# A change to a kernel

A Trainium2 kernel in raw Bass for eight cores. Each change is traced through the code before it is run; then its result is given, and at the end why.

## The inputs

From the reference program:

~~~python
D_MODEL = 1024
BATCH = 8
SEQ = 8192
DEPTH = 2
DEC_BATCH = 32
DEC_SEQ = 64
PAST_LEN = 4096
CHUNK = 64
MLP_CHUNK = 128
HEAD_DIM = 64
D_A = 512
N_HEADS_A = D_A // HEAD_DIM
D_B = 256
POOL_WINDOWS = (2, 4, 8, 16)
N_POOL_GROUPS = len(POOL_WINDOWS)
POOL_GROUP_DIM = D_B // N_POOL_GROUPS
POOL_STATE = max(POOL_WINDOWS) - 1
D_C = 256
N_HEADS_C = D_C // HEAD_DIM
CONV_W = 3
D_MIX = D_A + D_B + D_C
D_IN = 2 * D_A + D_B + 3 * D_C
D_FF = -(-8 * D_MODEL // (3 * 256)) * 256
ALPHA = (2 * DEPTH) ** 0.25
BETA = (8 * DEPTH) ** -0.25
LN_EPS = 1e-5
kernel_name = 'hybrid_stream_gmlp_pool_shortconv_step'
def setup_inputs(seed: int = 0) -> dict:
    key = jax.random.key(seed)
    ks = jax.random.split(key, 24)
    f32 = jnp.float32
    nrm = lambda k, shp, sc: jax.random.normal(k, shp, f32) * sc
    return {
        'x_prompt': nrm(ks[0], (BATCH, SEQ, D_MODEL), 1.0),
        'x_sample': nrm(ks[1], (DEC_BATCH, DEC_SEQ, D_MODEL), 1.0),
        'state_pool': nrm(ks[2], (DEPTH, DEC_BATCH, POOL_STATE, D_B), 1.0),
        'state_conv': nrm(ks[3], (DEPTH, DEC_BATCH, CONV_W - 1, D_C), 1.0),
        'ln_mix_g': 1.0 + nrm(ks[4], (DEPTH, D_MODEL), 0.02),
        'ln_mix_b': nrm(ks[5], (DEPTH, D_MODEL), 0.02),
        'w_in': nrm(ks[6], (DEPTH, D_MODEL, D_IN), D_MODEL ** -0.5),
        'v_norm_g': 1.0 + nrm(ks[7], (DEPTH, D_A), 0.02),
        'v_norm_b': nrm(ks[8], (DEPTH, D_A), 0.02),
        'w_spatial': nrm(ks[9], (DEPTH, N_HEADS_A, MLP_CHUNK, MLP_CHUNK), MLP_CHUNK ** -0.5),
        'b_spatial': 1.0 + nrm(ks[10], (DEPTH, N_HEADS_A, MLP_CHUNK), 0.02),
        'w_pool': nrm(ks[11], (DEPTH, N_POOL_GROUPS, POOL_GROUP_DIM, POOL_GROUP_DIM), POOL_GROUP_DIM ** -0.5),
        'pool_scale': 1.0 + nrm(ks[12], (DEPTH, D_B), 0.1),
        'conv_w': nrm(ks[13], (DEPTH, CONV_W, D_C), CONV_W ** -0.5),
        'w_out': nrm(ks[14], (DEPTH, D_MIX, D_MODEL), BETA * D_MIX ** -0.5),
        'ln_ffn_g': 1.0 + nrm(ks[15], (DEPTH, D_MODEL), 0.02),
        'ln_ffn_b': nrm(ks[16], (DEPTH, D_MODEL), 0.02),
        'w_gate': nrm(ks[17], (DEPTH, D_MODEL, D_FF), D_MODEL ** -0.5),
        'w_up': nrm(ks[18], (DEPTH, D_MODEL, D_FF), D_MODEL ** -0.5),
        'w_down': nrm(ks[19], (DEPTH, D_FF, D_MODEL), BETA * D_FF ** -0.5),
    }
~~~

## The kernel

This version passes the check below. Parts that the changes do not touch are left out, as marked.

~~~python
import contextlib
import math
import numpy as np
import concourse.bass as bass
import concourse.mybir as mybir
from concourse.bass_utils import run_bass_kernel_spmd
F32 = mybir.dt.float32
BF16 = mybir.dt.bfloat16
AF = mybir.ActivationFunctionType
ALU = mybir.AluOpType
D = 1024
DFF = 2816
NFC = 22
ALPHA = float(4 ** 0.25)
# ... lines 15 to 22 stand in the diff
        self.eng = eng
        self.fn = fn
        self.deps = []
# ... lines 26 to 29 left out
class Sched:
# ... lines 31 to 37 left out
    def add(self, eng, fn, reads=(), writes=(), dma_chan=None):
# ... lines 39 to 47 left out
        for k in reads:
            st = res.get(k)
            if st is None:
                st = res[k] = [{}, {}]
            for o in st[0].values():
                dep(o, True)
        for k in writes:
            st = res.get(k)
            if st is None:
                st = res[k] = [{}, {}]
# ... lines 58 to 64 left out
        for k in writes:
            st = res[k]
# ... lines 67 to 118 left out
    def emit(self, final_wait_eng="sp"):
# ... lines 120 to 133 left out
        with contextlib.ExitStack() as st:
            esem = {e: st.enter_context(nc.semaphore("s_" + e)) for e in self.ENGS}
            csem = {}
            for i, c in enumerate(chans):
                csem[c] = st.enter_context(nc.semaphore("c%d" % i))
# ... lines 139 to 143 left out
            def make(e):
                def body(eng):
                    for op in self.ops[e]:
                        todo = op.waits
                        for key, val in todo[:-1]:
                            eng.wait_ge(semof(key), val)
# ... lines 150 to 154 left out
                        elif op.sig > 0:
                            inst.then_inc(esem[op.eng], 1)
                    if e == final_wait_eng:
                        for c in chans:
                            eng.wait_ge(csem[c], 16 * self.chan_count[c])
# ... lines 160 to 163 left out
MAXC = 10
TW = MAXC * 128
def make_blocks():
    blocks = []
    for bi in range(8):
        subs = []
# ... lines 170 to 176 left out
def build():
    nc = bass.Bass("TRN2", target_bir_lowering=False)
    NP = 8192
    def din(name, shape):
        return nc.dram_tensor(name, shape, F32, kind="ExternalInput").ap()
    def dout(name, shape):
        return nc.dram_tensor(name, shape, F32, kind="ExternalOutput").ap()
    xp = din("xp", [NP, D])
    xs = din("xs", [256, D])
    spool = din("spool", [2, 60, 256])
    sconv = din("sconv", [2, 8, 256])
# ... lines 188 to 204 stand in the diff
    o_pool_s = dout("o_pool_s", [2, 60, 256])
    o_conv_p = dout("o_conv_p", [2, 2, 256])
    o_conv_s = dout("o_conv_s", [2, 8, 256])
    o_v = dout("o_v", [2, 256, 512])
    wbf = nc.dram_tensor("wbf", [2, NUNIT, 128, 2048], BF16).ap()
    sb = nc.alloc_sbuf_tensor
    ring = sb("ring", [128, NSLOT, 2048], BF16)
    xres = sb("xres", [128, MAXC, D], F32)
    xbf = sb("xbf", [128, 4, D], BF16)
    xT = sb("xT", [128, 8, TW], BF16)
    hid = sb("hid", [128, NFC * TW], BF16)
    sscr = sb("sscr", [128, 2, 512], F32)
    lng = sb("lng", [128, D], F32); lnbt = sb("lnbt", [128, D], F32)
    wsT = sb("wsT", [128, 32, 128], BF16)
    wpbd = sb("wpbd", [128, 4, 128], BF16)
    bmat = sb("bmat", [128, 8, 128], F32)
    idf = sb("idf", [128, 128], F32)
    idb = sb("idb", [128, 128], BF16)
    smalls = sb("smalls", [128, 240], F32)
    so = [0]
    def small(*shape):
        n = math.prod(shape)
        o = so[0]
        so[0] += n
        t = smalls[:, o:o + n]
        if len(shape) == 2:
            t = t.rearrange("p (a b) -> p a b", a=shape[0])
# ... lines 232 to 245 stand in the diff
    stin = sb("stin", [64, 2, 256], F32)
    ps = nc.alloc_psum_tensor("ps", [128, 8, 512], F32)
    SC0 = 12 * TW
    scr = hid[:, SC0:NFC * TW].bitcast(F32)
    def carve(o, w):
        return scr[:, o:o + w]
    xbuf = carve(0, 1056).rearrange("p (j t) -> p j t", j=2)
    pscr = carve(1056, 1056).rearrange("p (j t) -> p j t", j=2)
    zbuf = carve(2112, 1032).rearrange("p (j t) -> p j t", j=2)
    ybuf = carve(3144, 1024).rearrange("p (j t) -> p j t", j=2)
# ... lines 256 to 266 left out
    def cat(j, a, b):
        return hid[:, j * TW + a:j * TW + b]
    def hidv(f, a, b):
        return hid[:, f * TW + a:f * TW + b]
    def vn(c):
        return hid[:, 8 * TW + c * 512:8 * TW + (c + 1) * 512]
    def hid_alias(f):
# ... lines 274 to 278 left out
        lo, hi = (f - 12) * TW // 2, (f - 11) * TW // 2
        out = []
        for a, b, ks in SCK:
            if a < hi and b > lo:
                out += ks
# ... lines 284 to 290 stand in the diff
    def tick(tags=None, all_=False):
        i = 0
        while i < len(later):
            due, fn, tag = later[i]
            if all_ or due <= st["t"] or (tags is not None and tag in tags):
# ... lines 296 to 302 left out
    def alloc1():
        b = st["pb"] % 8
        st["pb"] += 1
        return b
    def alloc2():
        if st["pb"] % 2:
            st["pb"] += 1
        b = st["pb"] % 8
        st["pb"] += 2
        return b
    def PS(b):
# ... lines 314 to 364 stand in the diff
            emit_cast_load(n)
# ... lines 366 to 381 stand in the diff
        assert m == st["ld"], (m, st["ld"])
        if m < len(seq):
            emit_load(m)
        st["ld"] += 1
    def dram_rows(sub, c):
        src, dst = (xp, yp) if sub["kind"] == "p" else (xs, ys)
        r = sub["row"] + c * 128
# ... lines 389 to 397 stand in the diff
        st["xb"] += 1
        if s_ in held:
            tick(tags=[("xT", held[s_])])
        held[s_] = cc
        return s_
# ... lines 403 to 410 left out
    def fetch_one():
        sub, c, cc = fetch["list"][fetch["i"]]
        fetch["i"] += 1
        s_ = xslot(cc)
        src, _ = dram_rows(sub, c)
# ... lines 416 to 423 left out
    def need_xT(ccs):
        for cc in ccs:
            tick(tags=[("xT", cc)])
    def pdma(fn, reads=(), writes=()):
        ch = st["io"]
        st["io"] += 1
        return S.add("sp", fn, reads=list(reads), writes=list(writes), dma_chan=("pr", ch))
    pdma(lambda e: e.dma_start(out=idf[:], in_=ident), writes=["idf"])
    first = chunks_of(0)
    def cast_chunk(cc, lag):
        s_ = xslot(cc)
# ... lines 435 to 453 stand in the diff
    for n in range(12, NSLOT):
        emit_load(n)
# ... lines 456 to 464 stand in the diff
        S.add("sp", lambda e: e.dma_start(out=vng, in_=v_norm_g[l:l + 1, :].broadcast_to([128, 512])),
              writes=[("pscr", 0), ("pscr", 1)], dma_chan="pvg")
        S.add("sp", lambda e: e.dma_start(out=vnb, in_=v_norm_b[l:l + 1, :].broadcast_to([128, 512])),
              writes=[("pscr", 0), ("pscr", 1)], dma_chan="pvb")
    def load_ln(g, b, l):
        S.add("sp", lambda e: e.dma_start(out=lng[:], in_=g[l:l + 1, :].broadcast_to([128, D])),
# ... lines 471 to 538 stand in the diff
        lastsub = subs[-1]
        final = (bi == len(blocks) - 1 and l == 1)
        nxt_l = 1 - l
        def R(n):
# ... lines 543 to 549 stand in the diff
                                                          in1=vrs[:, cc - 1:cc + 1], op0=ALU.mult, op1=ALU.mult),
                  reads=[("vmv", cc - 1), ("vmv", cc), ("vrs", cc)], writes=[("vnm", cc)])
            for q in (c - 1, c):
                qq = sub["c0"] + q
                S.add("act", lambda e, qq=qq, b=banks[q]: e.activation(out=vn(qq), in_=ps[:, b, :], func=AF.Identity,
                                                                       scale=vrs[:, qq:qq + 1], bias=vnm[:, qq:qq + 1]),
                      reads=[PS(banks[q]), ("vrs", cc), ("vnm", cc)], writes=[("vn", qq)])
                if sub["kind"] == "s":
                    VG = [("pscr", 0), ("pscr", 1)]
                    S.add("dve", lambda e, q=q, qq=qq, b=banks[q]: e.scalar_tensor_tensor(
                        out=sscr[:, q % 2, :], in0=ps[:, b, :], scalar=vmv[:, qq, 0:1], in1=vng, op0=ALU.subtract, op1=ALU.mult),
                        reads=[("vmv", qq)] + VG, writes=[("sscr", q % 2), PS(banks[q])])
                    S.add("dve", lambda e, q=q, qq=qq: e.scalar_tensor_tensor(
                        out=vout[:, q, :], in0=sscr[:, q % 2, :], scalar=vrs[:, qq:qq + 1], in1=vnb, op0=ALU.mult, op1=ALU.add),
# ... lines 564 to 571 stand in the diff
                cc = sub["c0"] + c
                tick()
                need_xT([cc])
                b = banks[c] = alloc1()
                for kc in range(8):
# ... lines 577 to 583 stand in the diff
                if c % 2 == 0:
                    if pend is not None:
                        v_apply(sub, pend, banks)
                        pend = None
                    continue
# ... lines 589 to 594 left out
            v_apply(sub, pend, banks)
            if sample:
# ... lines 597 to 604 stand in the diff
            T = nch * 128
            t0 = c0 * 128
            nseg, seglen = (4, 64) if sample else (1, 512)
            var = 1 if sample else 0
            LP, LC = nseg * (15 + seglen), nseg * (2 + seglen)
            xk = [("xT", c0 + c) for c in range(nch)]
            lastu = sub is lastsub
# ... lines 612 to 615 left out
            def xb_valid(j):
                return xb_seg(j)[:, :, 15:]
            def z_valid(j, off=2):
                return z_seg(j)[:, :, off:off + seglen]
            def seg(ap2d):
# ... lines 621 to 655 stand in the diff
                    S.add("pe", lambda e, j=j, b=b: e.matmul(ps[:, b, 0:60], lhsT=stin[0:60, 0, j * 128:(j + 1) * 128], rhs=idf[0:60, 0:60],
                                                             start=True, stop=True),
                          reads=["stin", "idf"], writes=[PS(b)])
                    S.add("act", lambda e, j=j, b=b: e.copy(out=xb_seg(j)[:, :, 0:15], in_=ps[:, b, 0:60].rearrange("p (s q) -> p s q", s=4)),
                          reads=[PS(b)], writes=[("xbuf", j)])
                    b = alloc1()
                    S.add("pe", lambda e, j=j, b=b: e.matmul(ps[:, b, 0:8], lhsT=stin[0:8, 1, j * 128:(j + 1) * 128], rhs=idf[0:8, 0:8],
                                                             start=True, stop=True),
# ... lines 664 to 671 stand in the diff
            B = pscr[:, 1, :]
            AK, BK = ("pscr", 0), ("pscr", 1)
            def add(o, ok, a0, a1, ak):
                S.add("dve", lambda e: e.tensor_tensor(out=o, in0=a0, in1=a1, op=ALU.add), reads=ak, writes=[ok])
# ... lines 676 to 689 left out
            def pool0():
                X, XK = xbuf[:, 0, :], ("xbuf", 0)
                add(A[:, 1:LP], AK, X[:, 1:LP], X[:, 0:LP - 1], [XK])
                mac(B[:, 3:LP], BK, A[:, 1:LP - 2], msk[:, 0:1], A[:, 3:LP], [AK, "cst"])
                pool_diff(0)
            def pool1a():
                X, XK = xbuf[:, 1, :], ("xbuf", 1)
                add(A[:, 1:LP], AK, X[:, 1:LP], X[:, 0:LP - 1], [XK])
                add(B[:, 3:LP], BK, A[:, 3:LP], A[:, 1:LP - 2], [AK])
                add(A[:, 7:LP], AK, B[:, 7:LP], B[:, 3:LP - 4], [BK])
# ... lines 700 to 725 stand in the diff
                for j in range(2):
                    S.add("act", lambda e, j=j: e.copy(out=tl[:, j, 0:m1].rearrange("p (s q) -> p s q", s=nseg), in_=xb_seg(j)[:, :, seglen:seglen + 15]),
                          reads=[("xbuf", j)], writes=["tl"])
                    S.add("act", lambda e, j=j: e.copy(out=tl[:, j, 60:60 + m2].rearrange("p (s q) -> p s q", s=nseg), in_=z_seg(j)[:, :, seglen:seglen + 2]),
                          reads=[("zbuf", j)], writes=["tl"])
            def spatial(j):
                bz = alloc1()
# ... lines 733 to 741 left out
                nb = T // seglen if sample else nch
                wb = seglen if sample else 128
                S.add("dve", lambda e: e.scalar_tensor_tensor(
# ... lines 745 to 763 stand in the diff
                      reads=[("diff", j), "wpbd"], writes=[PS(b)])
# ... lines 765 to 777 stand in the diff
                    for j in range(2):
                        S.add("pe", lambda e, j=j, b=b, o=o, m=m: e.matmul(ps[0:m, b, j * 128:(j + 1) * 128], lhsT=tl[:, j, o:o + m], rhs=idf[:, :],
                                                                           start=True, stop=True),
                              reads=["tl", "idf"], writes=[PS(b)])
# ... lines 782 to 805 left out
        def stage_b(sub, c, cc, make_bf, store, lag):
            XK = ("xres", cc)
            S.add("dve", lambda e: e.scalar_tensor_tensor(out=xres[:, cc, :], in0=xres[:, cc, :], scalar=lneg[:, cc:cc + 1], in1=lng[:],
                                                          op0=ALU.add, op1=ALU.mult),
                  reads=[XK, ("lneg", cc), "lng"], writes=[XK])
            S.add("dve", lambda e: e.scalar_tensor_tensor(out=xres[:, cc, :], in0=xres[:, cc, :], scalar=lrs[:, cc:cc + 1], in1=lnbt[:],
                                                          op0=ALU.mult, op1=ALU.add),
                  reads=[XK, ("lrs", cc), "lnbt"], writes=[XK])
            if make_bf:
                s_ = xslot(cc)
                S.add("act", lambda e: e.copy(out=xbf[:, s_, :], in_=xres[:, cc, :]), reads=[XK], writes=[("xbf", s_)])
                after(lag, lambda: transpose_chunk(cc, s_), ("xT", cc))
            if store:
                dst = dram_rows(sub, c)[1]
                S.add("pool", lambda e: e.dma_start(out=dst, in_=xres[:, cc, :]), reads=[XK], dma_chan=("ys", cc))
                if bi + 1 < len(blocks):
                    for nsub, nc_, ncc in chunks_of(bi + 1):
                        if ncc == cc:
                            after(12.0, lambda a=(nsub, nc_, ncc): load_xres(*a))
        def proj_mm(sub, cc, un0, nk, src, src_key, last):
            tick()
            pb = alloc2()
            for k in range(nk):
                w = R(un0 + k // 2).rearrange("p (k n) -> p k n", k=2)[:, k % 2, :]
                for hf in range(2):
                    S.add("pe", lambda e, k=k, hf=hf, w=w: e.matmul(ps[:, pb + hf, :], lhsT=src(k, cc * 128, (cc + 1) * 128),
                                                                    rhs=w[:, hf * 512:(hf + 1) * 512], start=(k == 0), stop=(k == nk - 1)),
                          reads=[(src_key, k, sub["si"])] + RK(un0 + k // 2), writes=[PS(pb), PS(pb + 1)])
                    mm_time(512)
                if last and k % 2 == 1:
                    done(base + un0 + k // 2)
            return pb
# ... lines 838 to 849 stand in the diff
            stage_b(sub, c, cc, l == 0, l == 1, 9.0)
        def gu_block(sub, g, fi, nf):
            f = 4 * g + fi
            t0 = sub["c0"] * 128
            T = sub["nch"] * 128
            t1 = t0 + T
            si = sub["si"]
            xk = [("xT", sub["c0"] + c) for c in range(sub["nch"])]
            banks = []
            for wi in range(2):
                tick()
                b = alloc1()
                banks.append(b)
                for kc in range(8):
                    nk = 2 if nf == 4 else 4
                    un = U_GU0 + 4 * g + kc // nk
                    w = R(un)[:, wi * 1024:(wi + 1) * 1024].rearrange("p (k n) -> p k n", k=nk)[:, kc % nk, fi * 128:(fi + 1) * 128]
# ... lines 867 to 873 stand in the diff
                  reads=[PS(banks[1]), ("sscr", f % 2)], writes=[("hid", f, si)] + hid_alias(f))
        for sub in subs:
            if sub["kind"] == "s":
                load_vn(l)
            v_stage(sub)
# ... lines 879 to 903 stand in the diff
            for j in range(nu):
                done(base + U_GU0 + 4 * g + j)
            if g == 3 and l == 1 and bi + 1 < len(blocks):
                fetch["list"], fetch["i"] = chunks_of(bi + 1), 0
# ... lines 908 to 911 left out
        for i, (sub, c, cc) in enumerate(chs):
# ... lines 913 to 915 left out
    for bi in range(len(blocks)):
# ... lines 917 to 919 left out
    with nc.allow_non_contiguous_dma(reason="tiny per-partition parameter loads"):
        S.emit(final_wait_eng="sp")
    return nc
def _consts():
    cst = np.zeros((128, 34), np.float32)
    p = np.arange(128)
    up = (p >= 64)
    win = np.zeros((128, 2), np.float32)
    win[:, 0] = np.where(up, 4, 2)
    win[:, 1] = np.where(up, 16, 8)
    cst[:, 0:2] = 1.0 / win
    cst[:, 2:4] = up[:, None].astype(np.float32)
    for j in range(2):
# ... lines 933 to 945 stand in the diff
    for i in range(n_cores):
        m = dict(shared)
        m["xp"] = np.ascontiguousarray(xp[i])
        m["xs"] = np.ascontiguousarray(xs[4 * i:4 * i + 4].reshape(256, D))
# ... lines 950 to 961 left out
    return tuple(np.ascontiguousarray(a.astype(np.float32)) for a in (y_p, y_s, pp, pss, cp, cs, vs))
# ... lines 963 to 967 left out
~~~

## The check

Each version is built for the chip and then run in the instruction-level simulator with its race detector on. The run must end, and the outputs must be finite and agree with the reference within bounds. A version can fail by a data race, a semaphore race, a deadlock, NaN or inf, wrong values, a read of memory that it has not written, or a refusal by the build. The simulator fills memory that was never written with NaN and refuses most reads of bytes that still belong to an earlier tile.

## Change 1, to the kernel above

~~~diff
--- before.py
+++ after.py
@@ -15,8 +15,9 @@
 EPS = 1e-5
 NSLOT = 14
 NUNIT = 45
-U_V0, U_V1, U_XB, U_GC, U_H, U_U01, U_U23, U_GB, U_OUT0, U_GU0, U_DN0 = 0, 1, 2, 3, 4, 5, 6, 7, 8, 12, 34
+U_V, U_G, U_X, U_U, U_OUT0, U_GU0, U_DN0 = 0, 2, 4, 6, 8, 12, 34
 N_CORES = 8
+NCST = 66
 class _Op:
     __slots__ = ("eng", "fn", "deps", "is_dma", "chan", "sig", "idx", "waits", "vc")
     def __init__(self, eng, fn, is_dma, chan):
@@ -188,17 +189,12 @@
     ln_mix_g = din("ln_mix_g", [2, D]); ln_mix_b = din("ln_mix_b", [2, D])
     ln_ffn_g = din("ln_ffn_g", [2, D]); ln_ffn_b = din("ln_ffn_b", [2, D])
     v_norm_g = din("v_norm_g", [2, 512]); v_norm_b = din("v_norm_b", [2, 512])
-    w_in = din("w_in", [2, D, 2048])
-    w_spatial = din("w_spatial", [2, 8, 128, 128])
+    wun = din("wun", [2, NUNIT, 128, 2048])
+    wspT = din("wspT", [128, 2, 8, 128])
     b_spatial = din("b_spatial", [2, 8, 128])
     w_pool = din("w_pool", [2, 4, 64, 64])
-    pool_scale = din("pool_scale", [2, 256])
-    conv_w = din("conv_w", [2, 3, 256])
-    w_out = din("w_out", [2, D, D])
-    w_gate = din("w_gate", [2, D, DFF]); w_up = din("w_up", [2, D, DFF])
-    w_down = din("w_down", [2, DFF, D])
     ident = din("ident", [128, 128])
-    cst = din("cst", [128, 34])
+    cst = din("cst", [128, NCST])
     yp = dout("yp", [NP, D])
     ys = dout("ys", [256, D])
     o_pool_p = dout("o_pool_p", [2, 15, 256])
@@ -232,14 +228,14 @@
         elif len(shape) == 3:
             t = t.rearrange("p (a b c) -> p a b c", a=shape[0], b=shape[1])
         return t
-    cst_sb = small(34)
-    pscale = small(2, 2)
-    cw = small(2, 2, 3)
+    cst_sb = small(NCST)
+    pscale = cst_sb[:, 34:38].rearrange("p (l j) -> p l j", l=2)
+    cw = cst_sb[:, 38:50].rearrange("p (l j k) -> p l j k", l=2, j=2)
+    vgT = cst_sb[:, 50:58].rearrange("p (l j) -> p l j", l=2)
+    vbT = cst_sb[:, 58:66].rearrange("p (l j) -> p l j", l=2)
     mhalf = small(2)
     ptail = small(2, 2, 15)
     ctail = small(2, 2, 2)
-    vgT = small(2, 4)
-    vbT = small(2, 4)
     vst = small(2, 6)
     vmv = small(MAXC, 2)
     vrs, vnm, lsum, lneg, lsq, lrs = [small(MAXC) for _ in range(6)]
@@ -284,7 +280,7 @@
         return out
     HID_SCR = [("hid", f, s) for f in range(12, NFC) for s in range(3)]
     S = Sched(nc)
-    st = {"pb": 0, "ld": 0, "io": 0, "t": 0.0, "xb": 0}
+    st = {"pb": 0, "ld": 0, "io": 0, "t": 0.0, "xb": 0, "wb": False}
     later = []
     def after(us, fn, tag=None):
         later.append([st["t"] + us * 1000.0, fn, tag])
@@ -314,51 +310,12 @@
         return ("ps", b)
     def psb(b):
         return ps[:, b, :].bitcast(BF16).rearrange("p (k n) -> p k n", k=8)
-    UL = [("in", 512, 0, 4), ("in", 512, 4, 4)]
-    for c0 in (1024, 1536, 1792, 0, 256, 1280):
-        UL.append(("inF", c0))
-    for j in range(4):
-        UL.append(("out", j))
-    for g in range(5):
-        for j in range(4):
-            UL.append(("gu", g, j))
-    for j in range(2):
-        UL.append(("gu", 5, j))
-    for j in range(11):
-        UL.append(("down", j))
-    assert len(UL) == NUNIT
     blocks = make_blocks()
     seq = [(bi, l, ui) for bi in range(len(blocks)) for l in range(2) for ui in range(NUNIT)]
     def emit_cast_load(n):
         _, l, ui = seq[n]
         s_ = n % NSLOT
-        dst = ring[:, s_, :]
-        k = UL[ui]
-        jobs = []
-        if k[0] == "in":
-            _, c0, kc0, nk = k
-            src = w_in[l, kc0 * 128:(kc0 + nk) * 128, c0:c0 + 512].rearrange("(k p) n -> p k n", p=128)
-            jobs.append((dst.rearrange("p (k n) -> p k n", k=nk), src))
-        elif k[0] == "inF":
-            c0 = k[1]
-            src = w_in[l, :, c0:c0 + 256].rearrange("(k p) n -> p k n", p=128)
-            jobs.append((dst.rearrange("p (k n) -> p k n", k=8), src))
-        elif k[0] == "gu":
-            _, g, j = k
-            nf, nk = (4, 2) if g < 5 else (2, 4)
-            f0 = 4 * g
-            for wi, wsrc in enumerate((w_gate, w_up)):
-                src = wsrc[l, j * nk * 128:(j + 1) * nk * 128, f0 * 128:(f0 + nf) * 128].rearrange("(k p) n -> p k n", p=128)
-                jobs.append((dst[:, wi * 1024:(wi + 1) * 1024].rearrange("p (k n) -> p k n", k=nk), src))
-        else:
-            w = w_out if k[0] == "out" else w_down
-            j = k[1]
-            src = w[l, j * 256:(j + 1) * 256, :].rearrange("(k p) n -> p k n", p=128)
-            jobs.append((dst.rearrange("p (k n) -> p k n", k=2), src))
-        for wi, (d, s2) in enumerate(jobs):
-            S.add("pool", lambda e, d=d, s2=s2: e.dma_start(out=d, in_=s2),
-                  writes=[("ring", s_, wi)] if len(jobs) == 2 else [("ring", s_, 0), ("ring", s_, 1)],
-                  dma_chan=("cv", s_, wi))
+        S.add("pool", lambda e: e.dma_start(out=ring[:, s_, :], in_=wun[l, ui]), writes=[("ring", s_)], dma_chan=("cv", s_))
     def emit_load(n):
         bi, l, ui = seq[n]
         if bi == 0:
@@ -366,16 +323,16 @@
             return
         s_ = n % NSLOT
         S.add("sp", lambda e: e.dma_start(out=ring[:, s_, :], in_=wbf[l, ui]),
-              reads=[("wbf", l, ui)], writes=[("ring", s_, 0), ("ring", s_, 1)], dma_chan=("w", s_))
+              reads=[("wbf", l, ui)], writes=[("ring", s_)], dma_chan=("w", s_))
     kept = set()
     def use(n):
         assert n < st["ld"], (n, st["ld"])
         s_ = n % NSLOT
         bi, l, ui = seq[n]
-        if bi == 0 and n not in kept:
+        if bi == 0 and n not in kept and st["wb"]:
             kept.add(n)
             S.add("sp", lambda e: e.dma_start(out=wbf[l, ui], in_=ring[:, s_, :]),
-                  reads=[("ring", s_, 0), ("ring", s_, 1)], writes=[("wbf", l, ui)], dma_chan=("wb", s_))
+                  reads=[("ring", s_)], writes=[("wbf", l, ui)], dma_chan=("wb", s_))
         return s_
     def done(n):
         m = n + NSLOT
@@ -389,9 +346,9 @@
         return src[r:r + 128, :], dst[r:r + 128, :]
     def chunks_of(bi):
         return [(sub, c, sub["c0"] + c) for sub in blocks[bi] for c in range(sub["nch"])]
-    def load_xres(sub, c, cc):
+    def load_xres(sub, c, cc, eng="pool"):
         src, _ = dram_rows(sub, c)
-        S.add("pool", lambda e: e.dma_start(out=xres[:, cc, :], in_=src), writes=[("xres", cc)], dma_chan=("xl", cc))
+        S.add(eng, lambda e: e.dma_start(out=xres[:, cc, :], in_=src), writes=[("xres", cc)], dma_chan=("xl", cc))
     held = {}
     def xslot(cc):
         s_ = st["xb"] % 4
@@ -435,19 +392,16 @@
         S.add("act", lambda e: e.copy(out=xbf[:, s_, :], in_=xres[:, cc, :]), reads=[("xres", cc)], writes=[("xbf", s_)])
         after(lag, lambda: transpose_chunk(cc, s_), ("xT", cc))
     S.add("dve", lambda e: e.memset(mhalf, -0.5), writes=["mhalf"])
-    load_xres(*first[0])
-    emit_load(0)
-    emit_load(1)
-    for i in (1, 2, 3):
-        load_xres(*first[i])
-    for n in (2, 3, 4, 5):
+    for i in range(4):
+        load_xres(*first[i], eng="sp")
+    for n in range(6):
         emit_load(n)
     load_xres(*first[4])
-    load_xres(*first[5])
-    emit_load(6)
-    load_xres(*first[6])
-    load_xres(*first[7])
-    for n in (7, 8, 9, 10, 11):
+    for n in (6, 7):
+        emit_load(n)
+    for i in (5, 6, 7):
+        load_xres(*first[i])
+    for n in (8, 9, 10, 11):
         emit_load(n)
     load_xres(*first[8])
     load_xres(*first[9])
@@ -456,9 +410,9 @@
     st["ld"] = NSLOT
     S.add("act", lambda e: e.copy(out=idb[:], in_=idf[:]), reads=["idf"], writes=["idb"])
     for i in range(4):
-        cast_chunk(i, 0.0)
+        cast_chunk(i, 1.7 * i)
     for i in range(4, 10):
-        after((14.0 if i < 8 else 40.0) + 2.0 * (i - 4), lambda i=i: cast_chunk(i, 3.0), ("xT", i))
+        after((16.0 if i < 8 else 40.0) + 2.0 * (i - 4), lambda i=i: cast_chunk(i, 3.0), ("xT", i))
     S.add("dve", lambda e: e.memset(ptail, 0.0), writes=["ptail0", "ptail1"])
     S.add("dve", lambda e: e.memset(ctail, 0.0), writes=["ctail0", "ctail1"])
     def load_vn(l):
@@ -471,68 +425,54 @@
               writes=["lng"], dma_chan="plg")
         S.add("sp", lambda e: e.dma_start(out=lnbt[:], in_=b[l:l + 1, :].broadcast_to([128, D])),
               writes=["lnbt"], dma_chan="plb")
+    def load_states(l):
+        S.add("sp", lambda e: e.dma_start(out=stin[0:60, 0, :], in_=spool[l]), writes=["stin"], dma_chan="si1")
+        S.add("sp", lambda e: e.dma_start(out=stin[0:8, 1, :], in_=sconv[l]), writes=["stin2"], dma_chan="si2")
     stA = hid[:, 0:4096].bitcast(F32).rearrange("p (h j) -> p h j", j=128)
     stP = hid[:, 4096:5120].bitcast(F32).rearrange("p (b j) -> p b j", j=128)
-    onesb = hid[:, 5120:5184]
-    catA = hid[:, 8 * TW + 2048:8 * TW + 4096].rearrange("p (h j) -> p h j", j=128)
+    stQ = hid[:, 5120:7168].bitcast(F32).rearrange("p (h j) -> p h j", j=64)
+    onesb = hid[:, 7168:7232]
     KA = [("cat", j, s) for j in range(4) for s in range(3)]
-    KP = [("cat", 4, s) for s in range(3)]
-    KC = [("vn", c) for c in range(4, 8)]
-    S.add("dve", lambda e: e.memset(stP, 0.0), writes=KP)
+    KP = [("cat", j, s) for j in (3, 4, 5) for s in range(3)]
+    S.add("dve", lambda e: e.memset(stP, 0.0), writes=["stP"])
     S.add("dve", lambda e: e.memset(onesb, 1.0), writes=["onesb"])
     pdma(lambda e: e.dma_start(out=cst_sb, in_=cst), writes=["cst"])
-    pdma(lambda e: e.dma_start(out=stA, in_=w_spatial.rearrange("l h i j -> i (l h) j")), writes=KA)
-    for l in range(2):
-        pdma(lambda e, l=l: e.dma_start(out=vgT[:, l, :], in_=v_norm_g[l].rearrange("(c p) -> p c", p=128)), writes=[("vgT", l)])
-        pdma(lambda e, l=l: e.dma_start(out=vbT[:, l, :], in_=v_norm_b[l].rearrange("(c p) -> p c", p=128)), writes=[("vbT", l)])
+    pdma(lambda e: e.dma_start(out=stA, in_=wspT.rearrange("j l h i -> j (l h) i")), writes=KA)
+    pdma(lambda e: e.dma_start(out=stQ[64:128, :, :], in_=wspT[0:64, :, :, 0:64].rearrange("j l h i -> j (l h) i")), writes=["stQ"])
     for l in range(2):
         bsrc = b_spatial[l].rearrange("(pr two) i -> two pr i", two=2)
         for hh in range(2):
             pdma(lambda e, hh=hh, l=l, bsrc=bsrc: e.dma_start(out=bmat[hh * 64:(hh + 1) * 64, l * 4:l * 4 + 4, :],
                                                               in_=bsrc[hh].unsqueeze(0).broadcast_to([64, 4, 128])), writes=[("bmat", l)])
-    for l in range(2):
-        for k in range(3):
-            pdma(lambda e, l=l, k=k: e.dma_start(out=cw[:, l, :, k], in_=conv_w[l, k].rearrange("(c p) -> p c", p=128)), writes=[("cw", l, k)])
     wpsrc = w_pool.rearrange("l (j gg) c e -> gg c (l j) e", gg=2)
     for gg in range(2):
-        pdma(lambda e, gg=gg: e.dma_start(out=stP[gg * 64:(gg + 1) * 64, :, gg * 64:(gg + 1) * 64], in_=wpsrc[gg]), reads=KP, writes=["stP%d" % gg])
-    for l in range(2):
-        pdma(lambda e, l=l: e.dma_start(out=pscale[:, l, :], in_=pool_scale[l].rearrange("(c p) -> p c", p=128)), writes=[("pscale", l)])
+        pdma(lambda e, gg=gg: e.dma_start(out=stP[gg * 64:(gg + 1) * 64, :, gg * 64:(gg + 1) * 64], in_=wpsrc[gg]), reads=["stP"], writes=["stP%d" % gg])
+    load_states(0)
     def setup_spatial():
-        for q in range(2):
-            l = q
-            S.add("act", lambda e, l=l: e.copy(out=catA[:, l * 8:(l + 1) * 8, :], in_=stA[:, l * 8:(l + 1) * 8, :]), reads=KA, writes=[("catA", l)] + KC)
-        S.add("act", lambda e: e.copy(out=wpbd[:], in_=stP), reads=KP + ["stP0", "stP1"], writes=["wpbd"])
         for l in range(2):
             s0, s1 = l * 16, l * 16 + 8
-            b = alloc1()
-            for h in range(8):
-                S.add("pe", lambda e, l=l, h=h, b=b: e.transpose(out=psb(b)[:, h, :], in_=catA[:, l * 8 + h, :], identity=idb[:]),
-                      reads=[("catA", l), "idb"] + KC, writes=[PS(b)])
-            S.add("act", lambda e, b=b, s0=s0: e.copy(out=wsT[:, s0:s0 + 8, :], in_=psb(b)), reads=[PS(b)], writes=[("wsT", s0)])
+            S.add("act", lambda e, l=l, s0=s0: e.copy(out=wsT[:, s0:s0 + 8, :], in_=stA[:, l * 8:(l + 1) * 8, :]), reads=KA, writes=[("wsT", s0)])
             S.add("dve", lambda e, s0=s0: e.memset(wsT[64:128, s0:s0 + 8, 0:64], 0.0), writes=[("wsT", s0)])
-            b2 = alloc1()
-            for h in range(8):
-                S.add("pe", lambda e, l=l, h=h, b2=b2: e.matmul(ps[64:128, b2, h * 64:(h + 1) * 64], lhsT=catA[0:64, l * 8 + h, 0:64],
-                                                                rhs=idb[0:64, 0:64], start=True, stop=True),
-                      reads=[("catA", l), "idb"] + KC, writes=[PS(b2)])
-            S.add("dve", lambda e, s1=s1: e.memset(wsT[:, s1:s1 + 8, :], 0.0), writes=[("wsT", s1)])
-            S.add("act", lambda e, b2=b2, s1=s1: e.copy(out=wsT[64:128, s1:s1 + 8, 64:128],
-                                                        in_=ps[64:128, b2, :].rearrange("p (h i) -> p h i", h=8)),
-                  reads=[PS(b2)], writes=[("wsT", s1)])
-            S.add("act", lambda e, s0=s0, s1=s1: e.copy(out=wsT[0:64, s1:s1 + 8, 0:64], in_=wsT[0:64, s0:s0 + 8, 0:64]),
-                  reads=[("wsT", s0)], writes=[("wsT", s1)])
             b3 = alloc1()
             for h in range(8):
-                S.add("pe", lambda e, l=l, h=h, b3=b3, s0=s0: e.matmul(ps[(h % 2) * 64:(h % 2) * 64 + 64, b3, (h // 2) * 128:(h // 2 + 1) * 128],
-                                                                      lhsT=onesb, rhs=wsT[:, s0 + h, :], start=True, stop=True),
+                S.add("pe", lambda e, h=h, b3=b3, s0=s0: e.matmul(ps[(h % 2) * 64:(h % 2) * 64 + 64, b3, (h // 2) * 128:(h // 2 + 1) * 128],
+                                                                 lhsT=onesb, rhs=wsT[:, s0 + h, :], start=True, stop=True),
                       reads=["onesb", ("wsT", s0)], writes=[PS(b3)])
             for j in range(4):
                 S.add("dve", lambda e, l=l, j=j, b3=b3: e.scalar_tensor_tensor(
                     out=bmat[:, l * 4 + j, :], in0=ps[:, b3, j * 128:(j + 1) * 128], scalar=vbT[:, l, j:j + 1], in1=bmat[:, l * 4 + j, :],
                     op0=ALU.mult, op1=ALU.add),
-                    reads=[PS(b3), ("vbT", l), ("bmat", l)], writes=[("bmat", l)])
-        S.add("dve", lambda e: e.memset(onesb[0:1, 0:1], 1.0), reads=["onesb"], writes=KP)
+                    reads=[PS(b3), "cst", ("bmat", l)], writes=[("bmat", l)])
+    def setup_rest():
+        S.add("act", lambda e: e.copy(out=wpbd[:], in_=stP), reads=["stP", "stP0", "stP1"], writes=["wpbd"])
+        for l in range(2):
+            s1 = l * 16 + 8
+            S.add("dve", lambda e, s1=s1: e.memset(wsT[:, s1:s1 + 8, :], 0.0), writes=[("wsT", s1)])
+            S.add("act", lambda e, l=l, s1=s1: e.copy(out=wsT[0:64, s1:s1 + 8, 0:64], in_=stA[0:64, l * 8:(l + 1) * 8, 0:64]),
+                  reads=KA, writes=[("wsT", s1)])
+            S.add("act", lambda e, l=l, s1=s1: e.copy(out=wsT[64:128, s1:s1 + 8, 64:128], in_=stQ[64:128, l * 8:(l + 1) * 8, :]),
+                  reads=["stQ"], writes=[("wsT", s1)])
+        S.add("dve", lambda e: e.memset(onesb[0:1, 0:1], 1.0), reads=["onesb"], writes=["onesb", "stQ", "stP", "stP0", "stP1"] + KP)
     def block_layer(bi, l, base):
         subs = blocks[bi]
         chs = chunks_of(bi)
@@ -543,7 +483,7 @@
             return ring[:, use(base + n), :]
         def RK(n):
             s_ = (base + n) % NSLOT
-            return [("ring", s_, 0), ("ring", s_, 1)]
+            return [("ring", s_)]
         def v_apply(sub, c, banks):
             cc = sub["c0"] + c
             S.add("dve", lambda e: e.scalar_tensor_tensor(out=vnm[:, cc - 1:cc + 1], in0=vmv[:, cc - 1:cc + 1, 0], scalar=-1.0,
@@ -564,8 +504,8 @@
                         reads=[("sscr", q % 2), ("vrs", cc)] + VG, writes=["vout"])
         def v_stage(sub):
             sample = sub["kind"] == "s"
-            w0 = R(U_V0).rearrange("p (k n) -> p k n", k=4)
-            w1 = R(U_V1).rearrange("p (k n) -> p k n", k=4)
+            w0 = R(U_V).rearrange("p (k n) -> p k n", k=4)
+            w1 = R(U_V + 1).rearrange("p (k n) -> p k n", k=4)
             banks = {}
             pend = None
             for c in range(sub["nch"]):
@@ -577,7 +517,7 @@
                     w = (w0 if kc < 4 else w1)[:, kc % 4, :]
                     S.add("pe", lambda e, cc=cc, kc=kc, b=b, w=w: e.matmul(ps[:, b, :], lhsT=xT[:, kc, cc * 128:(cc + 1) * 128], rhs=w,
                                                                            start=(kc == 0), stop=(kc == 7)),
-                          reads=[("xT", cc)] + RK(U_V0 if kc < 4 else U_V1), writes=[PS(b)])
+                          reads=[("xT", cc)] + RK(U_V + kc // 4), writes=[PS(b)])
                     mm_time(512)
                 S.add("dve", lambda e, c=c, b=b: e.bn_stats(out=vst[:, c % 2, :], in_=ps[:, b, :]), reads=[PS(b)], writes=[("vst", c % 2)])
                 S.add("dve", lambda e, c=c, cc=cc: e.bn_aggr(out=vmv[:, cc, :], in_=vst[:, c % 2, :]), reads=[("vst", c % 2)], writes=[("vmv", cc)])
@@ -597,8 +537,8 @@
                 S.add("sp", lambda e: e.dma_start(out=o_v[l].rearrange("(c p) d -> p c d", p=128), in_=vout),
                       reads=["vout"], dma_chan="ov")
             if sub is lastsub:
-                done(base + U_V0)
-                done(base + U_V1)
+                done(base + U_V)
+                done(base + U_V + 1)
         def f_stage(sub):
             sample = sub["kind"] == "s"
             nch, c0, si = sub["nch"], sub["c0"], sub["si"]
@@ -621,35 +561,22 @@
                 return ap2d.rearrange("p (s q) -> p s q", s=nseg)
             def fm_group(un, j):
                 tick()
-                w = R(un).rearrange("p (k n) -> p k n", k=8)
+                ws = [R(un + i).rearrange("p (k n) -> p k n", k=4) for i in range(2)]
                 b = alloc1()
                 for kc in range(8):
-                    S.add("pe", lambda e, kc=kc, b=b, w=w: e.matmul(ps[:, b, 0:T], lhsT=w[:, kc, j * 128:(j + 1) * 128], rhs=xT[:, kc, t0:t0 + T],
-                                                                    start=(kc == 0), stop=(kc == 7)),
-                          reads=xk + RK(un), writes=[PS(b)])
+                    w = ws[kc // 4][:, kc % 4, j * 128:(j + 1) * 128]
+                    S.add("pe", lambda e, kc=kc, w=w: e.matmul(ps[:, b, 0:T], lhsT=w, rhs=xT[:, kc, t0:t0 + T], start=(kc == 0), stop=(kc == 7)),
+                          reads=xk + RK(un + kc // 4), writes=[PS(b)])
                     mm_time(T)
                 return b
-            if sample:
-                S.add("sp", lambda e: e.dma_start(out=stin[0:60, 0, :], in_=spool[l]), writes=["stin"], dma_chan="si1")
-                S.add("sp", lambda e: e.dma_start(out=stin[0:8, 1, :], in_=sconv[l]), writes=["stin2"], dma_chan="si2")
-            else:
+            if not sample:
+                S.add("act", lambda e: e.copy(out=zbuf[:, :, 0:2], in_=ctail[:, l, :, :]), reads=["ctail%d" % l],
+                      writes=[("zbuf", 0), ("zbuf", 1)] + (HID_SCR if sub["si"] == 0 else []))
                 S.add("act", lambda e: e.copy(out=xbuf[:, :, 0:15], in_=ptail[:, l, :, :]), reads=["ptail%d" % l],
-                      writes=[("xbuf", 0), ("xbuf", 1)] + (HID_SCR if sub["si"] == 0 else []))
-                S.add("act", lambda e: e.copy(out=zbuf[:, :, 0:2], in_=ctail[:, l, :, :]), reads=["ctail%d" % l],
-                      writes=[("zbuf", 0), ("zbuf", 1)])
+                      writes=[("xbuf", 0), ("xbuf", 1)])
             for j in range(2):
-                b = fm_group(U_XB, j)
-                S.add("act", lambda e, j=j, b=b: e.copy(out=xb_valid(j), in_=seg(ps[:, b, 0:T])), reads=[PS(b)], writes=[("xbuf", j)])
-            if lastu:
-                done(base + U_XB)
-            if not sample:
-                S.add("act", lambda e: e.copy(out=ptail[:, l, :, :], in_=xbuf[:, :, T:T + 15]), reads=[("xbuf", 0), ("xbuf", 1)],
-                      writes=["ptail%d" % l])
-            for j in range(2):
-                b = fm_group(U_GC, j)
+                b = fm_group(U_G, j)
                 S.add("act", lambda e, j=j, b=b: e.copy(out=z_valid(j), in_=seg(ps[:, b, 0:T])), reads=[PS(b)], writes=[("zbuf", j)])
-            if lastu:
-                done(base + U_GC)
             if sample:
                 for j in range(2):
                     b = alloc1()
@@ -664,8 +591,8 @@
                           reads=["stin2", "idf"], writes=[PS(b)])
                     S.add("act", lambda e, j=j, b=b: e.copy(out=z_seg(j)[:, :, 0:2], in_=ps[:, b, 0:8].rearrange("p (s q) -> p s q", s=4)),
                           reads=[PS(b)], writes=[("zbuf", j)])
-            if bi == 0 and l == 0 and sub["si"] == 0:
-                setup_spatial()
+                if l == 0:
+                    load_states(1)
             rw = cst_sb[:, 0:2]
             msk = cst_sb[:, 2:4]
             A = pscr[:, 0, :]
@@ -700,26 +627,37 @@
             def pool1b():
                 mac(B[:, 15:LP], BK, A[:, 7:LP - 8], msk[:, 1:2], A[:, 15:LP], [AK, "cst"])
                 pool_diff(1)
-            CWK = [("cw", l, 0), ("cw", l, 1), ("cw", l, 2)]
+            CWK = ["cst"]
             def conv(j):
                 ZK, YK = ("zbuf", j), ("ybuf", j)
                 yv = seg(ybuf[:, j, 0:T])
                 for k in (1, 2):
                     mac(yv, YK, z_valid(j, k), cw[:, l, j, k:k + 1], yv, [ZK, YK] + CWK)
-            pool0()
-            pool1a()
             for j in range(2):
-                b = fm_group(U_H, j)
+                b = fm_group(U_G, 2 + j)
                 S.add("dve", lambda e, j=j, b=b: e.tensor_tensor(out=z_valid(j), in0=z_valid(j), in1=seg(ps[:, b, 0:T]), op=ALU.mult),
                       reads=[PS(b), ("zbuf", j)], writes=[("zbuf", j)])
                 S.add("act", lambda e, j=j: e.activation(out=seg(ybuf[:, j, 0:T]), in_=z_valid(j, 0), func=AF.Copy, scale=cw[:, l, j, 0:1]),
                       reads=[("zbuf", j)] + CWK, writes=[("ybuf", j)])
-            if lastu:
-                done(base + U_H)
             if not sample:
                 S.add("act", lambda e: e.copy(out=ctail[:, l, :, :], in_=zbuf[:, :, T:T + 2]), reads=[("zbuf", 0), ("zbuf", 1)],
                       writes=["ctail%d" % l])
-            pool1b()
+            conv(0)
+            conv(1)
+            for j in range(2):
+                b = fm_group(U_X, j)
+                S.add("act", lambda e, j=j, b=b: e.copy(out=xb_valid(j), in_=seg(ps[:, b, 0:T])), reads=[PS(b)], writes=[("xbuf", j)])
+            if not sample:
+                S.add("act", lambda e: e.copy(out=ptail[:, l, :, :], in_=xbuf[:, :, T:T + 15]), reads=[("xbuf", 0), ("xbuf", 1)],
+                      writes=["ptail%d" % l])
+            pool0()
+            for j in range(2):
+                b = fm_group(U_X, 2 + j)
+                S.add("dve", lambda e, j=j, b=b: e.tensor_tensor(out=cat(6 + j, t0, t0 + T), in0=ybuf[:, j, 0:T], in1=ps[:, b, 0:T], op=ALU.mult),
+                      reads=[PS(b), ("ybuf", j)], writes=[("cat", 6 + j, si)])
+            pool1a()
+            if bi == 0 and l == 0 and sub["si"] == 0:
+                setup_spatial()
             states = sample or sub["last"]
             m1, m2 = 15 * nseg, 2 * nseg
             if states:
@@ -745,19 +683,21 @@
                     out=sscr[:, j % 2, 0:T].rearrange("p (c i) -> p c i", c=nb),
                     in0=ps[:, bz, 0:T].rearrange("p (c i) -> p c i", c=nb), scalar=vgT[:, l, j:j + 1],
                     in1=bmat[:, l * 4 + j:l * 4 + j + 1, 0:wb].broadcast_to([128, nb, wb]), op0=ALU.mult, op1=ALU.add),
-                    reads=[PS(bz), ("bmat", l), ("vgT", l)], writes=[("sscr", j % 2)])
+                    reads=[PS(bz), ("bmat", l), "cst"], writes=[("sscr", j % 2)])
             def u_part(j):
-                un = U_U01 if j < 2 else U_U23
-                bu = fm_group(un, j % 2)
-                if lastu and j % 2 == 1:
-                    done(base + un)
+                bu = fm_group(U_U, j)
                 S.add("dve", lambda e: e.tensor_tensor(out=cat(j, t0, t0 + T), in0=sscr[:, j % 2, 0:T], in1=ps[:, bu, 0:T], op=ALU.mult),
                       reads=[PS(bu), ("sscr", j % 2)], writes=[("cat", j, si)])
             for j in range(4):
                 spatial(j)
                 u_part(j)
-                if j in (1, 2):
-                    conv(j - 1)
+                if j == 1:
+                    pool1b()
+            if lastu:
+                for un in range(U_G, U_OUT0):
+                    done(base + un)
+            if bi == 0 and l == 0 and sub["si"] == 0:
+                setup_rest()
             for j in range(2):
                 b = alloc1()
                 S.add("pe", lambda e, j=j, b=b: e.matmul(ps[:, b, 0:T], lhsT=wpbd[:, l * 2 + j, :], rhs=diff[:, j, 0:T], start=True, stop=True),
@@ -765,13 +705,7 @@
                 mm_time(T)
                 S.add("act", lambda e, j=j, b=b: e.activation(out=cat(4 + j, t0, t0 + T), in_=ps[:, b, 0:T], func=AF.Identity,
                                                               scale=pscale[:, l, j:j + 1]),
-                      reads=[PS(b), ("pscale", l)], writes=[("cat", 4 + j, si)])
-            for j in range(2):
-                b = fm_group(U_GB, j)
-                S.add("dve", lambda e, j=j, b=b: e.tensor_tensor(out=cat(6 + j, t0, t0 + T), in0=ybuf[:, j, 0:T], in1=ps[:, b, 0:T], op=ALU.mult),
-                      reads=[PS(b), ("ybuf", j)], writes=[("cat", 6 + j, si)])
-            if lastu:
-                done(base + U_GB)
+                      reads=[PS(b), "cst"], writes=[("cat", 4 + j, si)])
             if states:
                 for o, m, dst, key in ((0, m1, sttm, "sttm"), (60, m2, sttm2, "sttm2")):
                     b = alloc1()
@@ -838,12 +772,16 @@
         owed = []
         def pay():
             while owed:
-                stage_b(*owed.pop(0), True, False, 12.0)
-        def out_chunk(sub, c, cc, last):
-            pb = proj_mm(sub, cc, U_OUT0, 8, cat, "cat", last)
+                stage_b(*owed.pop(0))
+        def out_chunk(i):
+            sub, c, cc = chs[i]
+            left = len(chs) - 1 - i
+            pb = proj_mm(sub, cc, U_OUT0, 8, cat, "cat", left == 0)
             stage_a(cc, pb)
             pay()
-            owed.append((sub, c, cc))
+            owed.append((sub, c, cc, True, False, {0: 11.0, 1: 9.0, 2: 7.0}.get(left, 5.5)))
+            if left == 0:
+                pay()
         def down_chunk(sub, c, cc, last):
             pb = proj_mm(sub, cc, U_DN0, NFC, hidv, "hid", last)
             stage_a(cc, pb)
@@ -867,7 +805,6 @@
                     S.add("pe", lambda e, kc=kc, b=b, w=w: e.matmul(ps[:, b, 0:T], lhsT=w, rhs=xT[:, kc, t0:t1], start=(kc == 0), stop=(kc == 7)),
                           reads=xk + RK(un), writes=[PS(b)])
                     mm_time(T)
-            pay()
             S.add("act", lambda e: e.activation(out=sscr[:, f % 2, 0:T], in_=ps[:, banks[0], 0:T], func=AF.Silu),
                   reads=[PS(banks[0])], writes=[("sscr", f % 2)])
             S.add("dve", lambda e: e.tensor_tensor(out=hidv(f, t0, t1), in0=sscr[:, f % 2, 0:T], in1=ps[:, banks[1], 0:T], op=ALU.mult),
@@ -879,25 +816,13 @@
             f_stage(sub)
             if bi == 0 and l == 0 and sub["si"] == 0:
                 load_ln(ln_mix_g, ln_mix_b, 0)
-        plan = [("o", i) for i in range(7)] + [("g", 0), ("o", 7)]
-        fi = 1
-        for i in range(8, len(chs)):
-            plan += [("g", fi), ("o", i)]
-            fi += 1
-        plan += [("g", i) for i in range(fi, 4)]
-        for kind, i in plan:
-            if kind == "o":
-                out_chunk(*chs[i], i == len(chs) - 1)
-            else:
-                need_xT(range(4))
-                gu_block(subs[0], 0, i, 4)
-                if i == fi:
-                    after(4.0, lambda: load_ln(ln_ffn_g, ln_ffn_b, l))
+                st["wb"] = True
+        for i in range(len(chs)):
+            out_chunk(i)
+        after(6.0, lambda: load_ln(ln_ffn_g, ln_ffn_b, l))
         for g in range(6):
             nf, nu = (4, 4) if g < 5 else (2, 2)
             for sub in subs:
-                if g == 0 and sub["si"] == 0:
-                    continue
                 need_xT([sub["c0"] + c for c in range(sub["nch"])])
                 for fi in range(nf):
                     gu_block(sub, g, fi, nf)
@@ -933,13 +858,39 @@
         for t in range(15):
             cst[:, 4 + 15 * j + t] = 1.0 / np.minimum(t + 1, win[:, j])
     return cst
-_WNAMES = ["ln_mix_g", "ln_mix_b", "ln_ffn_g", "ln_ffn_b", "v_norm_g", "v_norm_b", "w_in", "w_spatial", "b_spatial",
-           "w_pool", "pool_scale", "conv_w", "w_out", "w_gate", "w_up", "w_down"]
+_WNAMES = ["ln_mix_g", "ln_mix_b", "ln_ffn_g", "ln_ffn_b", "v_norm_g", "v_norm_b", "b_spatial", "w_pool"]
+def _tiles(w):
+    l, k, n = w.shape
+    return w.reshape(l, k // 128, 128, n).transpose(0, 2, 1, 3).reshape(l, 128, -1)
+def _units(inputs, f):
+    w_in, w_out = f(inputs["w_in"]), f(inputs["w_out"])
+    w_gate, w_up, w_down = f(inputs["w_gate"]), f(inputs["w_up"]), f(inputs["w_down"])
+    u = np.empty((2, NUNIT, 128, 2048), np.float32)
+    col = {U_V: np.r_[512:1024], U_G: np.r_[1536:2048], U_X: np.r_[1024:1536], U_U: np.r_[0:512]}
+    for u0, cols in col.items():
+        for i in range(2):
+            u[:, u0 + i] = _tiles(w_in[:, i * 512:(i + 1) * 512][:, :, cols])
+    for j in range(4):
+        u[:, U_OUT0 + j] = _tiles(w_out[:, j * 256:(j + 1) * 256])
+    for g in range(6):
+        nf, nk = (4, 2) if g < 5 else (2, 4)
+        for j in range(8 // nk):
+            for wi, w in enumerate((w_gate, w_up)):
+                u[:, U_GU0 + 4 * g + j, :, wi * 1024:(wi + 1) * 1024] = _tiles(w[:, j * nk * 128:(j + 1) * nk * 128, g * 512:g * 512 + nf * 128])
+    for j in range(11):
+        u[:, U_DN0 + j] = _tiles(w_down[:, j * 256:(j + 1) * 256])
+    return u
+def _columns(v, nc_):
+    return v.reshape(2, nc_, 128).transpose(2, 0, 1).reshape(128, 2 * nc_)
 def make_in_maps(inputs, n_cores):
     f = lambda a: np.ascontiguousarray(np.asarray(a, dtype=np.float32))
     shared = {k: f(inputs[k]) for k in _WNAMES}
+    shared["wun"] = _units(inputs, f)
+    shared["wspT"] = np.ascontiguousarray(f(inputs["w_spatial"]).transpose(3, 0, 1, 2))
     shared["ident"] = np.eye(128, dtype=np.float32)
-    shared["cst"] = _consts()
+    cwt = f(inputs["conv_w"]).reshape(2, 3, 2, 128).transpose(3, 0, 2, 1).reshape(128, 12)
+    shared["cst"] = np.ascontiguousarray(np.concatenate([_consts(), _columns(f(inputs["pool_scale"]), 2), cwt, _columns(f(inputs["v_norm_g"]), 4),
+                                                         _columns(f(inputs["v_norm_b"]), 4)], 1))
     xp = f(inputs["x_prompt"]); xs = f(inputs["x_sample"])
     sp = f(inputs["state_pool"]); sc = f(inputs["state_conv"])
     maps = []
~~~

### Trace

1. Hunks in diff order.
- Constants: `U_V, U_G, U_X, U_U` become pairs of units at 0, 2, 4, 6; `NCST = 66`.
- Inputs: `wun` and `wspT` replace the weight tensors; `cst` grows to [128, 66].
- Smalls: `pscale`, `cw`, `vgT`, `vbT` become views of `cst_sb`.
- `st["wb"]` is added and gates the write-back in `use`.
- Ring loads: one DMA per unit, key `("ring", s_)`.
- `load_xres` gains `eng`; the prologue order and the cast lags change.
- Staging in `hid`: `stA`, `stP`, new `stQ`, moved `onesb`; keys `KP` and "stP" change; `load_states` is added.
- `setup_spatial` is split into `setup_spatial` and `setup_rest`.
- `f_stage`: order becomes G, conv, X, pool, spatial/u; `setup_rest` is called after the `u_part` loop.
- `out_chunk`, `pay` and the block plan: the interleaving with g=0 is dropped.
- Host: `_units`, `_tiles`, `_columns`, and the transposed `w_spatial`.

2. Units and `wun`. In `_units`, column range `U_G: 1536:2048` holds the old 1536 and 1792 groups. `fm_group(U_G, 0..1)` gives columns 1536:1792, the old `U_GC`; j=2,3 gives the old `U_H`. `U_X` holds 1024:1536: j=0,1 is the old `U_XB`, j=2,3 is 1280:1536, the old `U_GB`. `U_U` holds 0:512. Unit i of a pair carries rows 512i..512i+511, and `ws[kc // 4][:, kc % 4, ...]` with k=4, n=512 matches `_tiles`. The FFN halves write 1024 columns: nk·nf·128 = 2·512 or 4·256, which fits. This closes. The load casts float32 to bf16 on the gpsimd queue, the queue the Trainium skill's DMA page requires for a cast.

3. Constants. Columns 34:38 hold l·2+j, 38:50 hold l, j, k from `transpose(3, 0, 2, 1)`, and 50:58 and 58:66 hold l·4+j. The four views use the same order. The readers name "cst", written by the one DMA. Closed.

4. Ring order. For the last sub, `done(base + U_V)` and `+1` come in `v_stage`, then 2..7 at the end of `f_stage`, then 8..11 in projection order. The assertion `m == st["ld"]` sees consecutive numbers. Could some unit never reach `wbf`? Only sub 0 of block 0, layer 0 runs with `wb` False; the later subs call `R` on the same units 0..7 before release. Closed, given that block 0 has ten chunks (`first[9]`) and so more than one sub.

5. Scratch keys. `HID_SCR` moves from the `xbuf` write to the `zbuf` write, which is now the first scratch write on ScalarE. `ybuf` depends on `zbuf`; `pscr` depends on `xbuf`, whose head copy follows on the same engine. No fault found here. `load_states(1)` writes "stin" and "stin2" after the PE matmuls that read them, so those reads order it.

6. Staging addresses, in bf16 columns of `hid`, with TW = 1280. `stA` is 0:4096 (16 heads of 256 columns). `stP` is 4096:5120 (4 blocks of 256). `stQ` is 5120:7168. `onesb` is 7168:7232. The `cat` rows are: 0 at 0, 1 at 1280, 2 at 2560, 3 at 3840:5120, 4 at 5120, 5 at 6400. Thus `stA` lies in rows 0..3, `stP` wholly in row 3, and `stQ` in rows 4 and 5.

7. Spatial values. `wspT` is [j, l, h, i], so `stA` already equals the former transpose, and `stQ[64:128]` holds j, i in 0:64, equal to the former PE product. The layout is right, provided the bytes are still there when read.

8. Are they still there? In `f_stage` of block 0, layer 0, si 0 the order is `setup_spatial()`, then `for j in range(4): spatial(j); u_part(j)`, then `setup_rest()`. With t0 = 0 and T = 512, `u_part` writes:
- j=0: 0:512, heads 0 and 1 of `stA`;
- j=1: 1280:1792, heads 5 and 6;
- j=2: 2560:3072, heads 10 and 11;
- j=3: 3840:4352, head 15 and columns 4096:4352, which are all of `stP` block 0.
Only afterwards does `setup_rest` copy `stA[0:64, ...]` and `stP`.

9. Ordering of the `stA` copies: they read `KA`, whose latest writers include `u_part`'s `("cat", j, 0)`. The tracker therefore makes ScalarE wait for the overwrite. Ordered, but with the wrong bytes: the sample weights `wsT[0:64, s1..]` get products in place of weights for heads 0, 1, 5, 6, 10, 11, 15. The values are finite bf16 pairs read as float32.

10. Ordering of the `stP` copy: `e.copy(out=wpbd[:], in_=stP)` has `reads=["stP", "stP0", "stP1"]`. `u_part(3)` on VectorE has `writes=[("cat", j, si)]`, that is ("cat", 3, 0). No key is shared. Could another wait order them? After `u_part(3)` the code emits only `done(...)`, ring loads on the gpsimd queue, before the wpbd copy. ScalarE meets no instruction that waits for `u_part(3)`, and `u_part(3)` cannot wait for the later-added copy. The closing memset lists "stP" and `KP`, but it sits on VectorE after both. So a VectorE write and a ScalarE read of 4096:4352 are unordered; the Trainium skill's architecture page states that engines run in parallel and synchronise only through semaphores.

11. The loads too: `pdma(... stP[gg * 64:...])` writes "stP0" and "stP1" on their own channels. Of the printed instructions before `u_part(3)`, none reads those keys, so VectorE's write of the same bytes is not ordered after those DMAs either. In the old code the copy and the closing `KP` memset both preceded `u_part(3)` on VectorE, which ordered this.

12. `pay` now runs inside `out_chunk` and drains `owed` at the last chunk, so every transpose is queued before `need_xT`. No fault there.

13. Ranking. The unordered pair on `stP` block 0 (DMA and ScalarE read against VectorE write) exists on every schedule and is met in the first sub. The overwritten `stA` and `stP` would also give finite wrong sample and pool results, seen only at the final comparison. The forecast is a data race, with wrong values behind it.

Verdict before the run: it fails with a data race (chance of passing: 3 in 100).

### Result

The version failed with a data race.

~~~text
RaceCondition: Single-core race (core 0)
WRITE(hid) without proper synchronization with prior op READ(hid) which is Activation instruction #34, but this WRITE is only synchronized with Activation instructions through #31.
Prior Instruction I-27776 : ACT TensorCopy wait:S[c22]>=16 out=[dt.bfloat16@wpbd_set:[[512, 128], [1, 512]]] in=[dt.float32@hid_set+2048:[[14080, 128], [1, 512]]]  update:S[s_act]++1
Current Instruction I-30600 : DVE TensorTensor wait:S[s_dve]>=52 out=[dt.bfloat16@hid_set+3840:[[28160, 128], [1, 512]]] in=[dt.float32@sscr_set+512:[[1024, 128], [1, 512]], dt.float32@ps_set+2560:[[4096, 128], [1, 512]]] op=AluOpType.mult  update:S[s_dve]++1
~~~

## Trying a fix

Step 10 found it: I-27776 is the `wpbd` copy of `stP` (float32 +2048, so columns 4096:5120) and I-30600 is `u_part(3)` writing from +3840, synchronized only through #31, not #34. Calling `setup_rest` before the loop also cures steps 8, 9 and 11.

~~~diff
--- before.py
+++ after.py
@@ -689,4 +689,6 @@
                 S.add("dve", lambda e: e.tensor_tensor(out=cat(j, t0, t0 + T), in0=sscr[:, j % 2, 0:T], in1=ps[:, bu, 0:T], op=ALU.mult),
                       reads=[PS(bu), ("sscr", j % 2)], writes=[("cat", j, si)])
+            if bi == 0 and l == 0 and sub["si"] == 0:
+                setup_rest()
             for j in range(4):
                 spatial(j)
@@ -697,6 +699,4 @@
                 for un in range(U_G, U_OUT0):
                     done(base + un)
-            if bi == 0 and l == 0 and sub["si"] == 0:
-                setup_rest()
             for j in range(2):
                 b = alloc1()
~~~

All staged bytes are now read before any `u_part`. The `stA` readers hold `KA`, and the closing memset waits for the `stP` and `stQ` readers before VectorE reaches `u_part(3)`; its `KP` write also orders the later `cat` rows 4 and 5. Rows 6 and 7 start at 7680, beyond `onesb`. No buffer or DMA is added. The remaining risk is a second fault hidden by this race, perhaps in scratch aliases on left-out lines. Chance of passing: 88 in 100.

The patched version stopped with an error in the simulator.

~~~text
RuntimeError: Attempt to update semaphore #165 c60 in software dma but it must start at 0 and instead its value is 16
~~~

### A second try, on top of the first

The run shows the first fault gone: no race on `hid` is reported, and another fault that it hid now shows. The message says a software DMA updates semaphore #165, c60, which must start at 0 but holds 16. Software DMAs are the "pool" ones. Change 1 gave `load_xres` an `eng`, and the prologue issues chunks 0 to 3 with `eng="sp"`, still on `("xl", cc)`. Each such load leaves 16. When `stage_b` later reloads the chunk through the "pool" default, the first software DMA on that channel finds 16. Mapping c60 to an `xl` channel is likely, since `chans` is built on left-out lines. The printed `cv`, `w`, `wb`, `pr` and `ys` channels each keep one queue. The repair needs one semaphore per queue and chunk; putting `eng` in the channel key keeps the early sync loads.

~~~diff
--- before.py
+++ after.py
@@ -349,5 +349,5 @@
     def load_xres(sub, c, cc, eng="pool"):
         src, _ = dram_rows(sub, c)
-        S.add(eng, lambda e: e.dma_start(out=xres[:, cc, :], in_=src), writes=[("xres", cc)], dma_chan=("xl", cc))
+        S.add(eng, lambda e: e.dma_start(out=xres[:, cc, :], in_=src), writes=[("xres", cc)], dma_chan=("xl", eng, cc))
     held = {}
     def xslot(cc):
~~~

Each `xl` channel now belongs to one queue, so the first software DMA on it starts at 0. Data order still follows the `("xres", cc)` key, as `("ring", s_)` already does across `cv` and `w`. Four channels are added, while change 1 removed fourteen `cv` channels and several `pr` ones, so the semaphore count stays below the old kernel's. Remaining risks are a mixed channel on a left-out line and a later hidden fault, including wrong values. Chance of passing: 87 in 100.

The patched version passed the check.

The run confirms the two moves together: the check passes, though the patched version was not run on a chip. No run tested the channel hunk without the moved `setup_rest()`. The patch cures both faults. It gives up the late `setup_rest()`, whose copies now precede the u products. Tying c60 to an `xl` channel was a guess at left-out lines, which the pass bears out. The printed lines show no other channel shared by two queues.

## Why change 1 failed

The rule that decides the first fault comes from the Trainium skill's architecture page: engines run in parallel, and shared bytes need a semaphore. `Sched` draws one only over a shared key. Before the change VectorE's closing memset, which writes `KP`, waited for the `wpbd` copy and stood ahead of `u_part(3)` on the same engine.

The second fault has its own rule. The run's message states that a semaphore updated by a software DMA must start at 0, and the Trainium skill's DMA page says the same of a DMA semaphore's first use. Before the change `load_xres` issued from "pool" alone, so no earlier load from another queue had counted on its channel.

A chip would be harmed by the first fault (not run): pool weights can be overwritten before the copy, and the `stA` copies wait for their overwrite.

The trace in hindsight. The forecast was right, by the reported pair. Steps 6, 8 and 10 decided it: addresses, emission order and the missing key.

Step 10 is false in "the code emits only `done(...)`": for si 0 of a ten-chunk block `lastu` is False, so nothing is emitted there. Step 13 is false in letting "The overwritten `stA` and `stP`" give wrong results alike: only `stA` is certain, while the `stP` copy is unordered and in the reported order reads first.

The first result settles the ACT/DVE pair. The `stA` overwrite, whose heads recount correctly, never reached a comparison: the patched version copies first. The DMA pair of step 11 is ordered there as well. Step 9's wait rests partly on left-out tracker lines. The trace lists that `load_xres` gains `eng` but never asks which queues then share its channel; the race hid that fault until the first try.

To carry over. When staging data is carved from a buffer and its last reader moves later, compare byte ranges and tracker keys with every write it now follows. Disjoint keys leave a race where no other instruction orders the pair, and a shared key can order the read after the overwrite. When a load moves to another queue, check which queues share its semaphore too.
